# Second block MLP up-projection: one wide matmul over adjacent high and low activation halves, with a new Scalar/Vector epilogue and interleaved weight splits

A Trainium2 kernel in raw Bass, reviewed for correctness before it was run.

## The reference

~~~python
import math
import jax, jax.numpy as jnp
from jax import lax
import numpy as np
D_MODEL = 2048
BATCH = 1
SEQ = 256
DEPTH = 2
D_FOURIER = D_MODEL // 2
FOURIER_GROUPS = 8
FOURIER_GROUP_DIM = D_FOURIER // FOURIER_GROUPS
V_HEAD_DIM = 128
D_ATTN = D_MODEL // 2
N_HEADS = D_ATTN // V_HEAD_DIM
QK_NOPE_DIM = 128
QK_ROPE_DIM = 64
QK_HEAD_DIM = QK_NOPE_DIM + QK_ROPE_DIM
Q_LORA_RANK = D_MODEL // 4
KV_LORA_RANK = D_MODEL // 8
D_MIX = D_FOURIER + D_ATTN
IN_SPLITS = (D_FOURIER, D_FOURIER, Q_LORA_RANK, KV_LORA_RANK, QK_ROPE_DIM, D_ATTN)
D_IN = sum(IN_SPLITS)
ROPE_THETA = 10000.0
Q_BLOCK = 128
NORM_EPS = 1e-6
DEEPNORM_ALPHA = (2 * DEPTH) ** 0.25
DEEPNORM_BETA = (8 * DEPTH) ** -0.25
def _layernorm(x, g=None, b=None):
    xf = x.astype(jnp.float32)
    mu = jnp.mean(xf, axis=-1, keepdims=True)
    var = jnp.mean(jnp.square(xf - mu), axis=-1, keepdims=True)
    y = (xf - mu) * lax.rsqrt(var + NORM_EPS)
    if g is not None:
        y = y * g.astype(jnp.float32) + b.astype(jnp.float32)
    return y.astype(x.dtype)
def _rmsnorm(x, g):
    xf = x.astype(jnp.float32)
    y = xf * lax.rsqrt(jnp.mean(jnp.square(xf), axis=-1, keepdims=True) + NORM_EPS)
    return (y * g.astype(jnp.float32)).astype(x.dtype)
def _rope_tables(positions, dtype):
    inv_freq = ROPE_THETA ** (-jnp.arange(0, QK_ROPE_DIM, 2, dtype=jnp.float32) / QK_ROPE_DIM)
    ang = positions.astype(jnp.float32)[..., None] * inv_freq
    return jnp.cos(ang).astype(dtype), jnp.sin(ang).astype(dtype)
def _apply_rope(x, cos, sin):
    x1, x2 = jnp.split(x, 2, axis=-1)
    return jnp.concatenate([x1 * cos - x2 * sin, x2 * cos + x1 * sin], axis=-1)
def _fourier_mix(u, w_fmix):
    B, S, _ = u.shape
    ug = u.reshape(B, S, FOURIER_GROUPS, FOURIER_GROUP_DIM).astype(jnp.float32)
    f = jnp.real(jnp.fft.fftn(ug, axes=(1, 3), norm="ortho")).astype(u.dtype)
    y = jnp.einsum("bsgc,gcd->bsgd", f, w_fmix)
    return y.reshape(B, S, D_FOURIER)
def _mla_attention(q_nope, q_rope, k_nope, k_rope, v):
    B, S, H, _ = q_nope.shape
    nb = S // Q_BLOCK
    scale = 1.0 / math.sqrt(QK_HEAD_DIM)
    qn = q_nope.reshape(B, nb, Q_BLOCK, H, QK_NOPE_DIM).transpose(1, 0, 2, 3, 4)
    qr = q_rope.reshape(B, nb, Q_BLOCK, H, QK_ROPE_DIM).transpose(1, 0, 2, 3, 4)
    def block(args):
        qn_b, qr_b = args
        s = (jnp.einsum("bqhd,bkhd->bhqk", qn_b, k_nope)
             + jnp.einsum("bqhr,bkr->bhqk", qr_b, k_rope)).astype(jnp.float32) * scale
        p = jax.nn.softmax(s, axis=-1).astype(v.dtype)
        return jnp.einsum("bhqk,bkhd->bqhd", p, v)
    o = lax.map(block, (qn, qr))
    return o.transpose(1, 0, 2, 3, 4).reshape(B, S, H * V_HEAD_DIM)
def first_inputs(seed: int = 0) -> dict:
    key = jax.random.key(seed)
    ks = jax.random.split(key, 16)
    f32 = jnp.float32
    x = jax.random.normal(ks[0], (BATCH, SEQ, D_MODEL), f32)
    c = jax.random.normal(ks[1], (BATCH, D_MODEL), f32)
    offs = jax.random.randint(ks[2], (BATCH, 1), 0, SEQ, dtype=jnp.int32)
    positions = (jnp.arange(SEQ, dtype=jnp.int32)[None, :] + offs).astype(jnp.int32)
    w_ada = jax.random.normal(ks[3], (DEPTH, D_MODEL, 3 * D_MODEL), f32) * D_MODEL ** -0.5
    b_ada = 0.02 * jax.random.normal(ks[4], (DEPTH, 3 * D_MODEL), f32)
    w_in = jax.random.normal(ks[5], (DEPTH, D_MODEL, D_IN), f32) * D_MODEL ** -0.5
    q_norm = 1.0 + 0.02 * jax.random.normal(ks[6], (DEPTH, Q_LORA_RANK), f32)
    w_q_b = jax.random.normal(ks[7], (DEPTH, Q_LORA_RANK, N_HEADS * QK_HEAD_DIM), f32) * Q_LORA_RANK ** -0.5
    kv_norm = 1.0 + 0.02 * jax.random.normal(ks[8], (DEPTH, KV_LORA_RANK), f32)
    w_kv_b = jax.random.normal(ks[9], (DEPTH, KV_LORA_RANK, N_HEADS * (QK_NOPE_DIM + V_HEAD_DIM)), f32) * KV_LORA_RANK ** -0.5
    w_fmix = jax.random.normal(ks[10], (DEPTH, FOURIER_GROUPS, FOURIER_GROUP_DIM, FOURIER_GROUP_DIM), f32) * FOURIER_GROUP_DIM ** -0.5
    w_out = jax.random.normal(ks[11], (DEPTH, D_MIX, D_MODEL), f32) * (D_MIX ** -0.5 * DEEPNORM_BETA)
    ln_g = 1.0 + 0.02 * jax.random.normal(ks[12], (DEPTH, D_MODEL), f32)
    ln_b = 0.02 * jax.random.normal(ks[13], (DEPTH, D_MODEL), f32)
    return {"x": x, "c": c, "positions": positions, "w_ada": w_ada, "b_ada": b_ada,
            "w_in": w_in, "q_norm": q_norm, "w_q_b": w_q_b, "kv_norm": kv_norm,
            "w_kv_b": w_kv_b, "w_fmix": w_fmix, "w_out": w_out, "ln_g": ln_g, "ln_b": ln_b}
def first_block(x, c, positions, w_ada, b_ada, w_in, q_norm, w_q_b, kv_norm, w_kv_b,
              w_fmix, w_out, ln_g, ln_b):
    B, S, D = x.shape
    cos, sin = _rope_tables(positions, x.dtype)
    cos_q, sin_q = cos[:, :, None, :], sin[:, :, None, :]
    c_act = jax.nn.silu(c)
    split_pts = list(np.cumsum(IN_SPLITS)[:-1])
    for l in range(DEPTH):
        mod = c_act @ w_ada[l] + b_ada[l]
        shift, scale, gate = jnp.split(mod, 3, axis=-1)
        h = _layernorm(x) * (1.0 + scale[:, None, :]) + shift[:, None, :]
        p = h @ w_in[l]
        u_f, z_f, cq, ckv, k_r, z_a = jnp.split(p, split_pts, axis=-1)
        y_f = _fourier_mix(u_f, w_fmix[l]) * jax.nn.silu(z_f)
        q = (_rmsnorm(cq, q_norm[l]) @ w_q_b[l]).reshape(B, S, N_HEADS, QK_HEAD_DIM)
        q_nope, q_rope = q[..., :QK_NOPE_DIM], _apply_rope(q[..., QK_NOPE_DIM:], cos_q, sin_q)
        kv = (_rmsnorm(ckv, kv_norm[l]) @ w_kv_b[l]).reshape(B, S, N_HEADS, QK_NOPE_DIM + V_HEAD_DIM)
        k_nope, v = kv[..., :QK_NOPE_DIM], kv[..., QK_NOPE_DIM:]
        k_rope = _apply_rope(k_r, cos, sin)
        y_a = _mla_attention(q_nope, q_rope, k_nope, k_rope, v) * jax.nn.silu(z_a)
        y = jnp.concatenate([y_f, y_a], axis=-1) @ w_out[l]
        x = _layernorm(DEEPNORM_ALPHA * x + gate[:, None, :] * y, ln_g[l], ln_b[l])
    return x
DEPTH_2 = 1
N_META = 16
POOL_WIDTH = D_MODEL // 2
POOL_WINDOWS = (2, 4, 8, 16)
N_POOL_GROUPS = len(POOL_WINDOWS)
POOL_GROUP_DIM = POOL_WIDTH // N_POOL_GROUPS
CONV_WIDTH = D_MODEL // 2
CONV_KERNEL = 31
D_FF = 4 * D_MODEL
IN_COLS = POOL_WIDTH + 2 * CONV_WIDTH + 2 * D_MODEL
RMS_EPS = 1e-6
LN_EPS = 1e-5
def rms_norm(x, g):
    xf = x.astype(jnp.float32)
    y = xf * lax.rsqrt(jnp.mean(xf * xf, axis=-1, keepdims=True) + RMS_EPS)
    return (y * g.astype(jnp.float32)).astype(x.dtype)
def layer_norm(x, g, b):
    xf = x.astype(jnp.float32)
    mu = jnp.mean(xf, axis=-1, keepdims=True)
    var = jnp.mean(jnp.square(xf - mu), axis=-1, keepdims=True)
    y = (xf - mu) * lax.rsqrt(var + LN_EPS)
    return (y * g.astype(jnp.float32) + b.astype(jnp.float32)).astype(x.dtype)
def causal_multiscale_pool(z, w_grp, scale):
    B, L, _ = z.shape
    zf = z.astype(jnp.float32).reshape(B, L, N_POOL_GROUPS, POOL_GROUP_DIM)
    cs = jnp.cumsum(zf, axis=1)
    pos = jnp.arange(L)
    means = []
    for g, w in enumerate(POOL_WINDOWS):
        csg = cs[:, :, g]
        lag = jnp.pad(csg[:, : L - w], ((0, 0), (w, 0), (0, 0)))
        cnt = jnp.minimum(pos + 1, w).astype(jnp.float32)[None, :, None]
        means.append((csg - lag) / cnt)
    pooled = jnp.stack(means, axis=2)
    d = (pooled - zf).astype(z.dtype)
    y = jnp.einsum('blgc,gcd->blgd', d, w_grp).reshape(B, L, POOL_WIDTH)
    return y * scale
def conformer_conv(v, gate, w_dw, b_dw, ln_g, ln_b):
    a = v * jax.nn.sigmoid(gate)
    c = lax.conv_general_dilated(
        a, w_dw[:, None, :], window_strides=(1,),
        padding=[(CONV_KERNEL - 1, 0)],
        dimension_numbers=('NWC', 'WIO', 'NWC'),
        feature_group_count=CONV_WIDTH) + b_dw
    return jax.nn.silu(layer_norm(c, ln_g, ln_b))
def second_inputs(seed: int = 0) -> dict:
    key = jax.random.key(seed)
    ks = jax.random.split(key, 24)
    f32 = jnp.float32
    n = lambda k, shape, s: jax.random.normal(k, shape, f32) * s
    gain = lambda k, shape: 1.0 + 0.05 * jax.random.normal(k, shape, f32)
    return {
        "x": jax.random.normal(ks[0], (BATCH, SEQ, D_MODEL), f32),
        "meta": n(ks[1], (N_META, D_MODEL), 1.0),
        "g_pre_mix": gain(ks[2], (DEPTH_2, D_MODEL)),
        "w_in": n(ks[3], (DEPTH_2, D_MODEL, IN_COLS), D_MODEL ** -0.5),
        "w_pool_grp": n(ks[4], (DEPTH_2, N_POOL_GROUPS, POOL_GROUP_DIM, POOL_GROUP_DIM), POOL_GROUP_DIM ** -0.5),
        "pool_scale": gain(ks[5], (DEPTH_2, POOL_WIDTH)),
        "w_pool_out": n(ks[6], (DEPTH_2, POOL_WIDTH, D_MODEL), POOL_WIDTH ** -0.5),
        "w_dw": n(ks[7], (DEPTH_2, CONV_KERNEL, CONV_WIDTH), CONV_KERNEL ** -0.5),
        "b_dw": n(ks[8], (DEPTH_2, CONV_WIDTH), 0.02),
        "conv_ln_g": gain(ks[9], (DEPTH_2, CONV_WIDTH)),
        "conv_ln_b": n(ks[10], (DEPTH_2, CONV_WIDTH), 0.02),
        "w_conv_out": n(ks[11], (DEPTH_2, CONV_WIDTH, D_MODEL), CONV_WIDTH ** -0.5),
        "w_o": n(ks[12], (DEPTH_2, D_MODEL, D_MODEL), D_MODEL ** -0.5),
        "g_post_mix": gain(ks[13], (DEPTH_2, D_MODEL)),
        "g_pre_mlp": gain(ks[14], (DEPTH_2, D_MODEL)),
        "w_up": n(ks[15], (DEPTH_2, D_MODEL, D_FF), D_MODEL ** -0.5),
        "w_down": n(ks[16], (DEPTH_2, D_FF, D_MODEL), D_FF ** -0.5),
        "g_post_mlp": gain(ks[17], (DEPTH_2, D_MODEL)),
    }
def second_block(x, meta, g_pre_mix, w_in, w_pool_grp, pool_scale, w_pool_out,
              w_dw, b_dw, conv_ln_g, conv_ln_b, w_conv_out, w_o, g_post_mix,
              g_pre_mlp, w_up, w_down, g_post_mlp):
    B = x.shape[0]
    meta_b = jnp.broadcast_to(meta[None].astype(x.dtype), (B, N_META, D_MODEL))
    h = jnp.concatenate([meta_b, x], axis=1)
    splits = np.cumsum([POOL_WIDTH, CONV_WIDTH, CONV_WIDTH, D_MODEL]).tolist()
    for l in range(DEPTH_2):
        u = rms_norm(h, g_pre_mix[l])
        proj = u @ w_in[l]
        z_pool, v_conv, g_conv, gate_a, gate_b = jnp.split(proj, splits, axis=-1)
        y_a = causal_multiscale_pool(z_pool, w_pool_grp[l], pool_scale[l]) @ w_pool_out[l]
        y_b = conformer_conv(v_conv, g_conv, w_dw[l], b_dw[l],
                             conv_ln_g[l], conv_ln_b[l]) @ w_conv_out[l]
        m = jax.nn.sigmoid(gate_a) * y_a + jax.nn.sigmoid(gate_b) * y_b
        h = h + rms_norm(m @ w_o[l], g_post_mix[l])
        u = rms_norm(h, g_pre_mlp[l])
        f = jnp.square(jax.nn.relu(u @ w_up[l])) @ w_down[l]
        h = h + rms_norm(f, g_post_mlp[l])
    return h[:, N_META:]
def setup_inputs(seed=0):
    out = dict(first_inputs(seed))
    for name, value in second_inputs(seed + 1).items():
        if name != "x":
            out[name + "_2"] = value
    return out
def reference(
    x, c, positions, w_ada, b_ada, w_in, q_norm, w_q_b, kv_norm, w_kv_b, w_fmix, w_out, ln_g,
    ln_b, meta_2, g_pre_mix_2, w_in_2, w_pool_grp_2, pool_scale_2, w_pool_out_2, w_dw_2, b_dw_2,
    conv_ln_g_2, conv_ln_b_2, w_conv_out_2, w_o_2, g_post_mix_2, g_pre_mlp_2, w_up_2, w_down_2,
    g_post_mlp_2,
):
    x = first_block(
        x, c, positions, w_ada, b_ada, w_in, q_norm, w_q_b, kv_norm, w_kv_b, w_fmix, w_out,
        ln_g, ln_b,
    )
    return second_block(
        x, meta_2, g_pre_mix_2, w_in_2, w_pool_grp_2, pool_scale_2, w_pool_out_2, w_dw_2,
        b_dw_2, conv_ln_g_2, conv_ln_b_2, w_conv_out_2, w_o_2, g_post_mix_2, g_pre_mlp_2,
        w_up_2, w_down_2, g_post_mlp_2,
    )
_drawn_inputs = setup_inputs
def setup_inputs(seed=0):
    import zlib
    import numpy as np
    out = dict(_drawn_inputs(seed))
    spreads = {}
    factors = {'b_ada': 6.314,
     'q_norm': 8.0,
     'w_q_b': 3.469,
     'kv_norm': 8.0,
     'b_dw_2': 3.34,
     'conv_ln_b_2': 6.497}
    for name, (base, spread) in spreads.items():
        noise = np.random.default_rng([zlib.crc32(name.encode()), seed]).standard_normal(out[name].shape)
        drawn = base * np.exp(spread * noise) if base else spread * noise
        out[name] = __import__('jax').numpy.asarray(drawn.astype(out[name].dtype))
    for name, factor in factors.items():
        out[name] = (out[name] * factor).astype(out[name].dtype)
    return out
~~~

## The kernel before

This version passed the check below.

Parts that the change does not touch are left out, as marked.

~~~python
from contextlib import ExitStack, contextmanager
import numpy as np
import concourse.bass as bass
from concourse import mybir
F32 = mybir.dt.float32
F32R = mybir.dt.float32r
I32 = mybir.dt.int32
ALU = mybir.AluOpType
ACT = mybir.ActivationFunctionType
AX = mybir.AxisListType
P = 128
T = 256
META = 16
TM = T + META
D = 2048
KT = D // P
DEPTH = 2
HEADS = 8
GROUPS = 8
ROPE = 64
QT = 512 // P
CT = 256 // P
LAT = QT + CT + 1
CONV = 1024 // P
TAPS = 31
WINDOWS = (2, 4, 8, 16)
FF_BLOCKS = 8192 // D
ALPHA = (2 * DEPTH) ** 0.25
SM_SCALE = 1.0 / float(np.sqrt(192.0))
CH = 16 * P
HALF = CH // 2
RAW = 3
FIRST = 3
L_FMIX = 4 * FIRST - 1
L_Z2 = L_FMIX + 2
L_DFT = L_Z2 + 1
L_FOUR = L_DFT + 1 - 6
L_HEAD = L_FOUR + 2 * GROUPS
L_OUT = L_HEAD + 2 * HEADS
PER_LAYER = L_OUT + KT
B2_MIX = DEPTH * PER_LAYER
MIX = 5
# ... lines 43 to 46 left out
CHUNKS = B2_FF + 2 * KT * FF_BLOCKS
ADA = 3 * DEPTH * KT
ADA0 = 2 * KT
VECTORS = (("c", KT), ("b_ada", 2 * DEPTH * KT), ("q_norm", DEPTH * QT), ("kv_norm", DEPTH * CT),
# ... lines 51 to 53 left out
COL = {}
NV = 0
# ... lines 56 to 58 left out
NC_ = 2 * P + 3
BLK = 512
CW_BANKS = (2, 3, 0, 1)
ROW_BANK = {2: 7, 3: 6, 4: 7}
LEAD = (0, 2, 1, 3)
LAT_ORDER = (4, 5, 0, 1, 2, 3)
PE_ADDS = tuple(L_FOUR + i for i in (6, 8, 10, 12)) + tuple(L_HEAD + i for i in (5, 7, 9, 11, 13)) \
    + tuple(L_OUT + i for i in (1, 4, 7, 9, 11))
PE_GROW = (1, 2, 3, 4, 5, 6, 7, 8)
PE_AREA = tuple(i for i in range(len(PE_ADDS)) if i not in PE_GROW)
PE_BEFORE = {b: a for s in (PE_GROW, PE_AREA[1:]) for a, b in zip(s, s[1:])}
GATE_ADDS = 12
PE_GATE_ADDS = KT - GATE_ADDS
W_ADDS = (0, 2, 5, 6, 9, 10)
RING_ADDS = (3 * KT // 2 - 1, 11)
DVE_ADDS = sum(RING_ADDS)
ROW_ADDS = {2: GATE_ADDS, 3: GATE_ADDS + KT - 1, 4: DVE_ADDS}
R_LNG, R_LNB, R_MIX, R_MLP = 0, DEPTH, 2 * DEPTH, 2 * DEPTH + 1
# ... lines 77 to 94 left out
AHEAD = 3
# ... lines 96 to 101 left out
def u_count(l, q):
    return 6 * l + max(q - 1, 1)
class Chain:
    def __init__(self, eng, sem):
# ... lines 106 to 113 left out
        base = self.n
        with self.eng.Fori(start, end) as i:
            self.i, self.per, self.n = i, per, base - start * per
            yield i
            assert self.n == base - start * per + per, (self.n - base + start * per, per)
        self.i, self.n = None, base + per * (end - start)
def build(nc, stream, ada0, ada, vectors, rows, taps, consts, positions, x, meta, out):
    with ExitStack() as ctx:
        def sb(name, cols, dt=F32):
            return ctx.enter_context(nc.sbuf_tensor(name, [P, cols], dt))
        def sem(name):
            return ctx.enter_context(nc.semaphore(name))
        raw = sb("raw", RAW * CH)
        w_hi = sb("w_hi", 2 * CH, F32R)
        w_lo = sb("w_lo", 2 * CH, F32R)
        area = sb("area", 3 * CH)
        X = sb("X", 2 * D)
        grow = sb("grow", D)
        a_hi = sb("a_hi", KT * TM, F32R)
        a_lo = sb("a_lo", KT * TM, F32R)
        y_hi = sb("y_hi", KT * T, F32R)
        y_lo = sb("y_lo", KT * T, F32R)
        lat_hi = sb("lat_hi", (QT + CT) * T, F32R)
        lat_lo = sb("lat_lo", (QT + CT) * T, F32R)
        st = sb("st", 14 * T, F32R)
        rope = sb("rope", T)
        sc = sb("sc", 4 * T)
        ln = sb("ln", 64)
        rs = sb("rs", 2 * T)
        zs = sb("zs", T)
        th = sb("th", TM)
        vec = sb("vec", NV)
        con = sb("con", NC_)
        mod = sb("mod", 2 * DEPTH * KT)
        ones = sb("ones", P)
        csil = sb("csil", 2 * KT)
        stat, quarter = csil[:, 0:8], csil[:, 8:9]
        pos, meta_rs = th[:, 0:T].bitcast(I32), th[:, T:TM]
        mt = sc[:, 3 * T:4 * T]
        row = rs
        taps_w = rope[:, 0:TAPS * CONV]
        mu, msum = grow[:, 0:T], grow[:, T:2 * T]
        scratch = nc.dram_tensor("row_scratch", (4, D), F32, kind="Internal").ap()
        row_parts = row[0:P:32, :]
        turned_row = zs[0:KT, 0:P]
        ps = ctx.enter_context(nc.psum_tensor("ps", [P, 8 * 512], F32))
        def bank(b, a=0, n=T):
            return ps[:, b * 512 + a:b * 512 + a + n]
        def two_tiles(t, i):
            return t[:, i * 2 * TM:(i + 1) * 2 * TM].rearrange("p (k t) -> p k t", k=2)[:, :, META:TM]
        def tiles(t, k):
            return t.rearrange("p (k t) -> p k t", k=k)
        def xt(t, j, n=BLK):
            return X[:, t * D + j * BLK:t * D + j * BLK + n]
        def spare(t, e, i, k, of_y):
            w = T if of_y else TM
            return t[:, (8 * e + i) * w:(8 * e + i + k) * w].rearrange("p (k t) -> p k t", k=k)[:, :, w - T:w]
        def staged_buf(q):
# ... lines 172 to 232 left out
        pool_z, pool_a, pool_b = (sc[:, at:at + TM] for at in (0, TM, 2 * TM))
        def a_tile(t, k, lo=META, n=T):
            return t[:, bass.ds(k * TM + lo, n)]
        landed = [sem("landed0"), sem("landed1")]
# ... lines 237 to 272 left out
        y_mul, y_h, y_l = sem("y_mul"), sem("y_h"), sem("y_l")
        q_h, q_l, qr_rot = sem("q_h"), sem("q_l"), sem("qr_rot")
        v_h, v_l = sem("v_h"), sem("v_l")
        s_ps, s_max, s_exp, p_ready = sem("s_ps"), sem("s_max"), sem("s_exp"), sem("p_ready")
        s_sum = sem("s_sum")
        pt_ps, pt_h, pt_l, o_ps = sem("pt_ps"), sem("pt_h"), sem("pt_l"), sem("o_ps")
        m_sq, m_acc = sem("m_sq"), sem("m_acc")
        am_y, am_h, am_l = sem("am_y"), sem("am_h"), sem("am_l")
        cv_tanh, cv_in, cv_done = sem("cv_tanh"), sem("cv_in"), sem("cv_done")
        pl_in, pl_sum, pl_h, pl_l = sem("pl_in"), sem("pl_sum"), sem("pl_h"), sem("pl_l")
        gp_h, gp_l = sem("gp_h"), sem("gp_l")
        cm_sum = sem("cm_sum")
        cm_pre, cm_fold, cn_r = sem("cm_pre"), sem("cm_fold"), sem("cn_r")
        cm_ps, cm_cent, cm_sq, cm_acc = sem("cm_ps"), sem("cm_cent"), sem("cm_sq"), sem("cm_acc")
        cn_y, cn_tanh, cn_mul, cn_h, cn_l = (sem(n) for n in ("cn_y", "cn_tanh", "cn_mul", "cn_h", "cn_l"))
        gt_tanh, gt_done = sem("gt_tanh"), sem("gt_done")
        mm_h, mm_l = sem("mm_h"), sem("mm_l")
        wo_out, wo_sq, h_new, h_sq = (sem(n) for n in ("wo_out", "wo_sq", "h_new", "h_sq"))
        f_relu, f_sq, f_hi, f_lo, f_acc = (sem(n) for n in ("f_relu", "f_sq", "f_hi", "f_lo", "f_acc"))
        f_osq, f_mul = sem("f_osq"), sem("f_mul")
        y_out, stored = sem("y_out"), sem("stored")
        SMALL = 2 * 16
        NORM = {n: i for i, n in enumerate(("meta", "lat0", "lat1", "conv"))}
        TOK = {n: i for i, n in enumerate(("pre0", "post0", "post0b", "pre1", "pre1b", "post1", "post1b", "mix", "mixb",
                                           "wo", "wob", "out", "outb"))}
        TOK0 = {"out0": 0, "out1": 4, "wo": 8, "down": 12}
        block = ctx.enter_context(nc.Block())
        @block.sync
        def _(sp):
            sp.dma_start(vec[:, :], vectors).then_inc(vec_in, 16)
            sp.dma_start(con[:, :], consts).then_inc(con_in, 16)
            sp.dma_start(pos, positions).then_inc(small, 16)
            sp.dma_start(mt, meta).then_inc(small, 16)
            sp.dma_start(X[:, :].rearrange("p (t d) -> p t d", t=2), x.rearrange("(t p) d -> p t d", p=P))\
                .then_inc(x_in, 16)
            for c in range(3):
                sp.dma_start(ada0_slot(c), ada0[c]).then_inc(ada0_landed[c], 16)
            def load(g, par, waits):
                if waits and isinstance(g, int):
                    if g >= RAW:
                        sp.wait_ge(lo_ready, 2 * g - 2 * RAW + 2)
                    sp.wait_ge(landed[par], 8 * (g - par))
                elif waits:
                    split_before = sp.snap(sp.to_reg(2 * g - 2 * RAW + 2))
                    landed_before = sp.snap(sp.to_reg(8 * (g - par)))
                    sp.wait_ge(lo_ready, split_before)
                    sp.wait_ge(landed[par], landed_before)
                sp.dma_start(raw[:, bass.ds((g % RAW) * CH, CH)],
                             stream[bass.ds(g, 1)].rearrange("a p n -> (a p) n")).then_inc(landed[par], 16)
            early = {8: 0, 10: 1, 13: 2, 16: 3, 18: 4, 21: 5, 24: 6, 26: 7, 29: 8}
            for c in range(3, ADA0):
# ... lines 324 to 416 left out
            pool.dma_start(taps_w, taps).then_inc(taps_in, 16)
            pool.wait_ge(gt_done, 2 * AHEAD)
            row(grow[:, :], R_MIX, grow_in)
            pool.wait_ge(wo_out, 8)
            row(grow[:, :], R_MLP, grow_in)
        @block.tensor
        def _(pe):
            def mm3(o, w, a, first, last, shared=False):
                pe.matmul(o, w[1], a[0], start=first, stop=False, skip_group_check=shared)
                pe.matmul(o, w[0], a[1], start=False, stop=False, skip_group_check=shared)
                return pe.matmul(o, w[0], a[0], start=False, stop=last, skip_group_check=shared)
            def wb(par, k, n=P):
                at = par * CH + k * P
                return w_hi[:, at:at + n], w_lo[:, at:at + n]
            def a_ops(k):
                return a_tile(a_hi, k), a_tile(a_lo, k)
            def am_ops(k):
                return a_tile(a_hi, k, 0, TM), a_tile(a_lo, k, 0, TM)
            def y_ops(k):
                return y_hi[:, k * T:(k + 1) * T], y_lo[:, k * T:(k + 1) * T]
            def half(g, h):
                pe.wait_ge(lo_ready, 2 * g + h + 1)
            def blocks(par, o, ops, ks, first, last, w0=0):
                for k in ks:
                    r = mm3(o, wb(par, w0 + k), ops(k), first and k == ks[0], last and k == ks[-1])
                return r
            def chunk(g, par, o, ops):
                half(g, 0)
                blocks(par, o, ops, range(8), True, False)
                half(g, 1)
                blocks(par, o, ops, range(8, 16), False, True).then_inc(weights_used, 1)
            def turned_bank(n, q, i, t):
                return bank(turn_banks(n, q)[i // 2], i % 2 * T + t * P, P)
            def turn_token(n, q, t):
                for i in range(4):
                    if n < 3:
                        src = staged_buf(q)[:, t * BLK + i * P:t * BLK + (i + 1) * P]
# ... lines 454 to 457 left out
            def turn_tokens(n, q):
# ... lines 459 to 464 left out
                for t in range(2):
                    if n == 3:
                        pe.wait_ge(h_new, 4 * t + q + 1)
                    elif n == 0 or q >= 2:
                        pe.wait_ge(staged, 8 * n + 2 * q + t + 1)
                    else:
# ... lines 471 to 503 left out
            def fourier_weights(l, js):
                g = l * PER_LAYER + L_FMIX
                for j in js:
                    if j < 2:
                        half(g, j)
                    elif j == 2:
                        pe.wait_ge(uk_l, l + 1)
                    else:
                        pe.wait_ge(z_ready, 16 * l + 2)
                    o = mm3(bank(CW_BANKS[j], 0, 512), wb(slot_of(g), 8 + j // 2), wb(slot_of(g), 4 * (j % 2), 512),
                            True, True)
                    o.then_inc(weights_used if j == 3 else cw_ps, 1)
            def last_quarter(l):
                pieces(l, 3, 0)
                pieces(l, 3, 1)
                if l:
                    pe.wait_ge(fm_y, 2 * KT)
                else:
                    pe.wait_ge(col_in, 4)
                half(l * PER_LAYER + L_FMIX, 1)
                fourier_weights(l, range(4))
                pieces(l, 3, 2)
            def two_chunks(g, outs, ops, n, q, cs=range(2)):
                for c in cs:
                    if q % 2 == 0:
                        half(g + c, q // 2)
                    for i in range(4):
                        k = 4 * q + (i if q else LEAD[i])
                        if q == 0 and i < 3:
                            pe.wait_ge(lead_lo, 3 * (n - 2) + 2 + i)
                        elif q == 0 or k % 2 == 0:
                            pe.wait_ge(ln_lo, 8 * n + k // 2 + 1)
                        o = mm3(outs[c], wb((g + c) % 2, k), ops(k), k == 0, k == KT - 1)
                    if q == 3:
                        o.then_inc(weights_used, 1)
            def first_two(g, outs, ops, n):
                turn_first(n)
                two_chunks(g, outs, ops, n, 0)
                turn_tokens(n, 2)
                two_chunks(g, outs, ops, n, 1)
                turn_tokens(n, 3)
                two_chunks(g, outs, ops, n, 2, (0,))
                two_chunks(g, outs, ops, n, 3, (0,))
                two_chunks(g, outs, ops, n, 2, (1,))
                two_chunks(g, outs, ops, n, 3, (1,))
            def token_chunk(g, par, q, banks, ops, second_free=None):
                def products(t, kks):
                    for kk in kks:
                        o = mm3(bank(banks[t], 0, BLK), ops(4 * q + kk, t), wb(par, 4 * kk, BLK),
                                q + kk == 0, q == 3 and kk == 3)
                    return o
                half(g, 0)
                products(0, range(2))
                if second_free:
                    pe.wait_ge(v_l, second_free)
                products(1, range(2))
                half(g, 1)
                o = products(0, range(2, 4))
                if q == 3:
                    o.then_inc(first_tok, 1)
                products(1, range(2, 4)).then_inc(weights_used, 1)
            def last_chunk(g, par, q, t, banks, ops, of_y):
                spares = (y_hi, y_lo) if of_y else (a_hi, a_lo)
                for kk in range(4):
                    if t == 0 and kk % 2 == 0:
                        half(g + q, kk // 2)
                    if q % 2:
                        w = tuple(spare(s, q // 2, 2 * kk, 2, of_y) for s in spares)
# ... lines 572 to 635 left out
            pe.wait_ge(m_sq, 1)
            pe.matmul(bank(1, 0, META), ones[:, :], rs[:, 0:META], start=True, stop=True).then_inc(m_acc, 1)
            p = 0
            for c in range(ADA0):
# ... lines 640 to 658 left out
            for l in range(DEPTH):
                G = l * PER_LAYER
# ... lines 661 to 772 left out
                def head(h, first, second=False):
# ... lines 774 to 790 left out
                    half(g + 1, 1)
                    blocks(par, bank(2), a_ops, range(8, 16), False, True).then_inc(weights_used, 1)
                    pe.wait_ge(q_l, 3 * (8 * l + h) + 3)
                    if first:
# ... lines 795 to 926 left out
                for b in range(2):
                    pool_part(i, b)
                    conv_part(i, b)
            for c in range(12):
                j, q = c // 4, c % 4
                if j == 0:
                    pe.wait_ge(mm_l, 2 * q + 2)
                if q == 0 and j >= 2:
                    pe.wait_ge(wo_out, 2 * (j - 1))
                    pe.wait_ge(wo_sq, 2 * (j - 1))
                token_chunk(B2_WO + c, (B2_WO + c) % 2, q, (wo_bank(j, 0), wo_bank(j, 1)), a_tok)
            pe.wait_ge(wo_out, 4)
            pe.wait_ge(wo_sq, 4)
            for t, qs in enumerate(((0, 1, 2, 3), (0, 2, 1, 3))):
                for q in qs:
                    last_chunk(B2_WO + 12, (B2_WO + 12) % 2, q, t, (wo_bank(3, 0), wo_bank(3, 1)), a_tok, True)
            def up(f, i, b, first):
                if not first:
                    pe.wait_ge(f_relu, 16 * f + 2 * i + b - 1)
                chunk(B2_FF + 32 * f + 2 * i + b, (B2_FF + b) % 2, bank(b), a_ops)
            def down(f, first, last):
                for c in range(12 if last else 16):
                    j, q = c // 4, c % 4
                    if j == 0:
                        pe.wait_ge(f_lo, 16 * f + 4 * q + 4)
                    if q == 0 and not (first and j < 2):
                        pe.wait_ge(f_acc, 8 * f + 2 * (j - 1))
                    token_chunk(B2_FF + KT + 32 * f + c, (B2_FF + c) % 2, q, (down_bank(j, 0), down_bank(j, 1)), y_tok)
                if last:
                    pe.wait_ge(f_acc, 8 * f + 4)
                    for t, qs in enumerate(((0, 1, 2, 3), (0, 2, 1, 3))):
                        for q in qs:
                            last_chunk(B2_FF + KT + 32 * f + 12, (B2_FF + 12) % 2, q, t,
                                       (down_bank(3, 0), down_bank(3, 1)), y_tok, False)
            first_two(B2_FF, (bank(0), bank(1)), a_ops, 3)
            with pe.Fori(1, KT // 2) as i:
                for b in range(2):
                    up(0, i, b, False)
# ... lines 965 to 976 left out
        def _(ac):
            def split(g, par, slot, dft=False, used=None, halves=range(2)):
                ac.wait_ge(landed[par], 8 * (g - par) + 16)
                if not (isinstance(g, int) and g < 2):
                    ac.wait_ge(weights_used, g - 1 if used is None else used)
                for h in halves:
                    n = HALF // 2 if dft else second_half(g) if h else HALF
                    at = h * (HALF // 2 if dft else HALF)
                    to = dft_hi[:, at:at + n] if dft else w_hi[:, slot * CH + at:slot * CH + at + n]
                    ac.copy(to, raw[:, bass.ds((g % RAW) * CH + at, n)]).then_inc(hi_ready, 1)
            def after(g, base):
                split(g + 2, base % 2, slot_of(base + 2))
# ... lines 989 to 1021 left out
            def scaled(n, q, gain):
                ac.wait_ge(tr_ps, 4 * n + q + 1)
                for i in range(4):
                    m = 4 * q + (i if q else LEAD[i])
                    if q == 0 and i >= 2:
                        ac.wait_ge(lead_lo, 3 * (n - 2) + i)
                    ac.activation(a_tile(a_hi, m), turned_tile(n, m), ACT.Copy, scale=v(gain, m)).then_inc(fm_hi, 1)
            ac.wait_ge(vec_in, 16)
            ac.activation(csil[:, 0:KT], v("c", 0, KT), ACT.Tanh, scale=0.5).then_inc(c_tanh, 1)
            def take_row(r):
                ac.wait_ge(ada0_used, 4 * r + 4)
                if r:
                    ac.wait_ge(col_ps, r)
                ac.copy(row[:, :], bank(2, 0, 512)).then_inc(row_in, 1)
            def take_turned(q):
                ac.wait_ge(tr_ps, q + 1)
                ac.copy(xn(y_hi, q), bank(turn_banks(0, q)[0], 0, 4 * T)).then_inc(xn_h, 1)
            ac.wait_ge(rope_arg, 1)
            ac.activation(rope[:, :], zs[:, :], ACT.Sin).then_inc(rope_sin, 1)
# ... lines 1041 to 1062 left out
            for l in range(DEPTH):
                G = l * PER_LAYER
# ... lines 1065 to 1089 left out
                def lat_square(i):
                    if i:
                        ac.wait_ge(lat_acc, 6 * l + i)
                    ac.activation(sc[:, 2 * T:3 * T], lat_ps(LAT_ORDER[i]), ACT.Square).then_inc(lat_sq, 1)
                def gate_tanh(of):
                    ac.activation(th[:, 0:T], of, ACT.Tanh, scale=0.5).then_inc(z_tanh, 1)
                def t_part(q):
                    ac.wait_ge(t_ps, 8 * l + q + 1)
                    ac.copy(t_hi, bank(3, 0, 2 * T)).then_inc(t_h, 1)
                def y_part(t):
                    ac.wait_ge(y_mul, 16 * l + t + 1)
                    ac.copy(y_hi[:, bass.ds(t * T, T)], sc[:, 2 * T:3 * T]).then_inc(y_h, 1)
                early(10)
                ac.wait_ge(weights_used, G + 10)
                gate_tanh(bank(1))
                ac.copy(kept_hi, bank(0, 0, 2 * T)).then_inc(uk_h, 1)
                early(L_FMIX)
                ac.wait_ge(z_ready, 16 * l + 1)
# ... lines 1108 to 1110 left out
                cw(1)
                ac.copy(u_hi, lat_ps(LAT)).then_inc(u_h, 1)
                cw(2)
                cw(3)
# ... lines 1115 to 1136 left out
                t_part(2)
                ac.copy(u_hi, bank(0)).then_inc(u_h, 1)
                ac.wait_ge(weights_used, g + 2)
                ac.wait_ge(z_ready, 16 * l + 3)
# ... lines 1141 to 1144 left out
                def group(q):
                    g = G + L_FOUR + 2 * q
                    ac.wait_ge(weights_used, g + 1)
                    ac.copy(u_hi, bank(0)).then_inc(u_h, 1)
                    after(g, g)
                    y_part(q - 1)
# ... lines 1151 to 1154 left out
                def latents(tiles_):
                    for m in tiles_:
                        ac.wait_ge(lat_y, 6 * l + m + 1)
                        ac.copy(lat_hi[:, m * T:(m + 1) * T], sc[:, (m % 2) * T:(m % 2 + 1) * T]).then_inc(lat_h, 1)
                if l:
                    latents(range(3))
# ... lines 1161 to 1167 left out
                ac.wait_ge(kr_sum, l + 1)
                ac.copy(kr_hi, bank(4)).then_inc(kr_h, 1)
                y_part(GROUPS - 1)
                def turned(h):
                    ac.wait_ge(pt_ps, 8 * l + h + 1)
                    ac.copy(pt_hi, bank(3, 0, 2 * T)).then_inc(pt_h, 1)
                def take_rows(r):
                    ac.wait_ge(ada_rows, r - 1)
                    ac.copy(row[:, :], bank(ROW_BANK[r], 0, BLK)).then_inc(row_in, 1)
                def head(h, first):
                    g, g0 = G + L_HEAD + 2 * h, G + L_HEAD
                    ac.wait_ge(weights_used, g + 1)
                    ac.copy(qn_hi, bank(0)).then_inc(q_h, 1)
                    ac.copy(kn_hi, bank(1)).then_inc(q_h, 1)
                    ac.wait_ge(qr_rot, 8 * l + h + 1)
                    ac.copy(qr_hi, sc[:, 3 * T:4 * T]).then_inc(q_h, 1)
                    if h == 0:
                        ac.wait_ge(landed[(g + 2) % 2], 8 * (g + 2 - (g + 2) % 2) + 16)
                        at = (g + 2) % RAW * CH + 12 * P
                        ac.copy(row[:, :], raw[:, at:at + BLK]).then_inc(bias_in, 1)
                    after(g, g0)
                    if not first:
# ... lines 1190 to 1196 left out
                    ac.wait_ge(q_l, 3 * (8 * l + h) + 2)
                    ac.copy(vv_hi, bank(1, T)).then_inc(v_h, 1)
                    after(g + 1, g0 + 1)
                    if not first:
# ... lines 1201 to 1265 left out
            def mix_tile(j, par, first):
# ... lines 1267 to 1269 left out
                ac.wait_ge(weights_used, g + 2)
                ac.activation(th[:, :], bank(1, 0, TM), ACT.Tanh, scale=0.5).then_inc(cv_tanh, 1)
                after(g + 1, p0 + 1)
                ac.wait_ge(weights_used, g + 3)
                if not first:
                    ac.wait_ge(pl_sum, j)
                ac.copy(pool_z, bank(2, 0, TM)).then_inc(pl_in, 1)
                after(g + 2, p0)
                for b in range(2):
# ... lines 1279 to 1281 left out
                    if b == 0:
                        after(g + 3, p0 + 1)
                        ac.wait_ge(pl_sum, j + 1)
                        ac.copy(y_hi[:, bass.ds(j * T, T)], zs[:, :]).then_inc(pl_h, 1)
                    else:
                        after(g + 4, p0)
# ... lines 1288 to 1296 left out
            def squared(i):
# ... lines 1298 to 1300 left out
                ac.activation(sc[:, (i % 2) * 2 * T:(i % 2 + 1) * 2 * T], conv_out[:, 2 * i * T:(2 * i + 2) * T],
                              ACT.Square).then_inc(cm_sq, 1)
            def gate_b(i, b):
                g = gate_chunk(i, b)
# ... lines 1305 to 1372 left out
            def wo_square(j, t):
# ... lines 1374 to 1377 left out
                if j:
                    ac.wait_ge(wo_sq, 2 * j + t - 1)
                ac.activation(sc[:, t * BLK:(t + 1) * BLK], bank(wo_bank(j, t), 0, BLK), ACT.Square,
                              accum_out=sums(t, j, 1)).then_inc(wo_sq, 1)
            ac.activation(stat[:, 0:1], ones[:, 0:1], ACT.Sqrt)
# ... lines 1383 to 1387 left out
            last_split(B2_WO + 12, 1, True, B2_WO)
            wo_square(2, 0)
            wo_square(2, 1)
            last_split(B2_WO + 12, 2, True, B2_WO)
            last_split(B2_WO + 12, 3, True, B2_WO)
            wo_square(3, 0)
            root("wo", 0, 1e-6, scale=1.0 / D)
            for c in range(2):
                split(B2_FF + c, (B2_FF + c) % 2, slot_of(B2_FF + c), used=B2_FF - 3 + c)
            wo_square(3, 1)
            root("wob", 1, 1e-6, scale=1.0 / D)
            for q in range(4):
                scaled(3, q, "g_pre_mlp")
            def up(f, i, b, first):
                m = 16 * f + 2 * i + b
                g = B2_FF + 32 * f + 2 * i + b
                ac.wait_ge(weights_used, g + 1)
                if not first:
                    ac.wait_ge(f_lo, m - 1)
                elif b == 0:
                    split(g + 2, g % 2, slot_of(g), halves=(0,))
                ac.activation(sc[:, b * T:(b + 1) * T], bank(b), ACT.Relu).then_inc(f_relu, 1)
                ac.wait_ge(f_relu, m + 1)
                ac.activation(y_hi[:, bass.ds((2 * i + b) * T, T)], sc[:, b * T:(b + 1) * T], ACT.Square)\
                    .then_inc(f_hi, 1)
                if first and b == 0:
                    split(g + 2, g % 2, slot_of(g), halves=(1,))
                else:
                    after(g, B2_FF + b)
            def down(f, last=False):
                for c in range(11 if last else 16):
                    g = B2_FF + KT + 32 * f + c
                    ac.wait_ge(weights_used, g + 1)
                    after(g, B2_FF + c)
                    if last and c % 4 == 3:
                        square_f(c // 4, 0)
                        square_f(c // 4, 1)
                if last:
                    g = B2_FF + KT + 32 * f
                    last_split(g + 12, 1, False, g)
                    square_f(2, 0)
                    square_f(2, 1)
                    last_split(g + 12, 2, False, g)
                    last_split(g + 12, 3, False, g)
            def square_f(j, t):
                ac.wait_ge(f_acc, 8 * (FF_BLOCKS - 1) + 2 * j + t + 1)
                if j:
                    ac.wait_ge(f_osq, 2 * j + t - 1)
                ac.activation(sc[:, t * BLK:(t + 1) * BLK], wide[:, t * D + j * BLK:t * D + (j + 1) * BLK], ACT.Square,
                              accum_out=sums(t, j, 1)).then_inc(f_osq, 1)
            for b in range(2):
                up(0, 0, b, True)
                ac.activation(wide[:, b * D:(b + 1) * D], X[:, b * D:(b + 1) * D], ACT.Square,
                              accum_out=var(b)).then_inc(h_sq, 1)
            with ac.Fori(1, KT // 2) as i:
# ... lines 1443 to 1460 left out
        def _(ve):
            own = Chain(ve, dve)
            def split(g, slot, dft=False, halves=range(2)):
                for h in halves:
                    ve.wait_ge(hi_ready, 2 * g + h + 1)
# ... lines 1466 to 1490 left out
            def add_ada(n, par, prev, first=0):
# ... lines 1492 to 1494 left out
                if first:
                    if first > 2:
                        ve.wait_ge(ada_rows, first - 2)
                    ve.tensor_scalar(ada_acc, chunk, c, None, ALU.mult).then_inc(ada_step, 1)
                else:
                    ve.wait_ge(ada_step, prev)
# ... lines 1501 to 1532 left out
            def split_modulated(n, i):
                pair = staged_buf(i // 2)[:, (i % 2) * 2 * T:(i % 2 + 1) * 2 * T]
                if n and i == 0:
                    ve.wait_ge(fm_y, KT * n + 1)
                    own.link(ve.tensor_copy(a_tile(a_hi, 0), pair[:, 0:T]))
                    sub_hi(a_tile(a_lo, 0), pair[:, 0:T], a_tile(a_hi, 0)).then_inc(lead_lo, 1)
                    ve.wait_ge(fm_y, KT * n + 2)
                    ve.tensor_copy(a_tile(a_hi, 1), pair[:, T:2 * T]).then_inc(fm_hi, 1)
                    ve.wait_ge(fm_hi, 8 * n + 1)
                    sub_hi(a_tile(a_lo, 1), pair[:, T:2 * T], a_tile(a_hi, 1)).then_inc(ln_lo, 1)
                    return
                ve.wait_ge(fm_y, KT * n + 2 * i + 2)
                if n == 0:
# ... lines 1546 to 1549 left out
                    own.link(o)
                ve.tensor_copy(two_tiles(a_hi, i), tiles(pair, 2)).then_inc(fm_hi, 1)
                ve.wait_ge(fm_hi, 8 * n + i + 1)
                sub_hi(two_tiles(a_lo, i), tiles(pair, 2), two_tiles(a_hi, i)).then_inc(ln_lo, 1)
            def split_scaled_first(n, gain):
                for i, m in enumerate(LEAD):
# ... lines 1556 to 1608 left out
            ve.tensor_scalar(ang[:, :], ang[:, :], float(np.float32(3.1415925)), float(np.float32(-3.1415925)),
                             ALU.min, ALU.max).then_inc(rope_arg, 1)
            ve.wait_ge(x_in, 16)
            for t in range(2):
# ... lines 1613 to 1617 left out
            def take_turned(q):
                ve.wait_ge(xn_h, q + 1)
                sub_hi(xn(y_lo, q), bank(turn_banks(0, q)[0], 0, 4 * T), xn(y_hi, q)).then_inc(xn_l, 1)
            ve.wait_ge(tok_var, TOK["pre0"] + 1)
            invert("pre0", 0, 2)
# ... lines 1623 to 1660 left out
            for l in range(DEPTH):
                G = l * PER_LAYER
# ... lines 1663 to 2005 left out
            for j in range(CONV):
# ... lines 2007 to 2023 left out
                s = slice(j * T, (j + 1) * T)
                sub_hi(y_lo[:, s], zs[:, :], y_hi[:, s]).then_inc(pl_l, 1)
                taps(j, 16, 24)
                after(g + 4, g)
# ... lines 2028 to 2031 left out
            def pooled():
                ve.wait_ge(gp_h, CONV)
                for m in range(CONV):
                    s = slice((CONV + m) * T, (CONV + m + 1) * T)
                    ve.scalar_tensor_tensor(out=y_lo[:, s], in0=grp_ps(m), scalar=v("pool_scale", m),
                                            in1=y_hi[:, s].bitcast(F32), op0=ALU.mult, op1=ALU.subtract).then_inc(gp_l, 1)
            def square_sum(i):
                ve.wait_ge(cm_sq, i + 1)
# ... lines 2040 to 2044 left out
            def conv_lo(p):
                s = slice(2 * p * T, (2 * p + 2) * T)
                ve.wait_ge(cn_h, p + 1)
                ve.scalar_tensor_tensor(out=y_lo[:, s], in0=conv_pair(p), scalar=0.5, in1=y_hi[:, s].bitcast(F32),
                                        op0=ALU.mult, op1=ALU.subtract).then_inc(cn_l, 1)
            def ahead_split(s, halves=range(2)):
                split(B2_GATE + s, slot_of(B2_GATE + s), halves=halves)
            ve.wait_ge(cv_done, CONV)
# ... lines 2053 to 2145 left out
            for j in range(4):
                h_block(0, j)
            split(B2_FF, slot_of(B2_FF))
            split(B2_FF + 1, slot_of(B2_FF + 1))
            ve.wait_ge(wo_sq, 8)
            total("wob", 1)
            wo_block(3, 1)
            ve.wait_ge(wo_out, 8)
            invert("wob", 1)
            for j in range(3):
                h_block(1, j)
            split_scaled_first(3, "g_pre_mlp")
            h_block(1, 3)
            for i in range(2, KT // 2):
                split_scaled(3, i, "g_pre_mlp")
            def up(f, i, b, first=False):
                m = 16 * f + 2 * i + b
                g = B2_FF + 32 * f + 2 * i + b
                r, s = sc[:, b * T:(b + 1) * T], sc[:, (2 + b) * T:(3 + b) * T]
                if first:
                    split(g + 2, slot_of(g), halves=(0,))
                ve.wait_ge(f_relu, m + 1)
                ve.tensor_tensor(s, r, r, ALU.mult).then_inc(f_sq, 1)
                ve.wait_ge(f_sq, m + 1)
                ve.wait_ge(f_hi, m + 1)
                at = bass.ds((2 * i + b) * T, T)
                sub_hi(y_lo[:, at], s, y_hi[:, at]).then_inc(f_lo, 1)
                if first:
                    split(g + 2, slot_of(g), halves=(1,))
                else:
                    after(g, B2_FF + b)
            def down_block(f, j, t):
                if t:
                    ve.wait_ge(weights_used, B2_FF + KT + 32 * f + 4 * j + 4)
                else:
                    ve.wait_ge(first_tok, TOK0["down"] + 4 * f + j + 1)
                o = wide[:, t * D + j * BLK:t * D + (j + 1) * BLK]
                p_ = bank(down_bank(j, t), 0, BLK)
                if isinstance(f, int) and f == 0:
                    ve.tensor_copy(o, p_).then_inc(f_acc, 1)
                else:
                    ve.wait_ge(f_acc, 8 * f + 2 * j + t - 7)
                    ve.tensor_tensor(o, o, p_, ALU.add).then_inc(f_acc, 1)
            def down(f, last=False):
                for c in range(11 if last else 16):
                    after(B2_FF + KT + 32 * f + c, B2_FF + c)
                    if c % 4 == 3:
                        down_block(f, c // 4, 0)
                        down_block(f, c // 4, 1)
                        if last and c > 3:
                            for t in range(2):
                                scale_f(c // 4 - 1, t)
                if last:
                    g = B2_FF + KT + 32 * f + 12
                    last_split(g, 1, False)
                    for t in range(2):
# ... lines 2202 to 2305 left out
def kernel(**i):
# ... lines 2307 to 2336 left out
    for name, a in arrays.items():
        arrays[name] = a = np.ascontiguousarray(a)
        aps[name] = nc.dram_tensor(f"in_{name}", a.shape, mybir.dt.from_np(a.dtype), kind="ExternalInput").ap()
    out = nc.dram_tensor("out", (T, D), F32, kind="ExternalOutput").ap()
# ... lines 2341 to 2345 left out
~~~

## The change

The up-projection used three 256-column matmuls per weight tile. The change puts `a_hi` and `a_lo` in one tensor, so a single 512-column matmul streams both against `w_hi`, and a second 256-column matmul adds `w_lo * a_hi`. The Scalar engine copies the second half of the bank out. The Vector engine adds the first half and forms relu squared with one `scalar_tensor_tensor`, and each engine places the two halves of the next weight split around the steps where it would wait for the other.

~~~diff
--- before.py
+++ after.py
@@ -128,10 +128,10 @@
         w_lo = sb("w_lo", 2 * CH, F32R)
         area = sb("area", 3 * CH)
         X = sb("X", 2 * D)
         grow = sb("grow", D)
-        a_hi = sb("a_hi", KT * TM, F32R)
-        a_lo = sb("a_lo", KT * TM, F32R)
+        a_both = sb("a", 2 * KT * TM, F32R)
+        a_hi, a_lo = a_both[:, 0:KT * TM], a_both[:, KT * TM:2 * KT * TM]
         y_hi = sb("y_hi", KT * T, F32R)
         y_lo = sb("y_lo", KT * T, F32R)
         lat_hi = sb("lat_hi", (QT + CT) * T, F32R)
         lat_lo = sb("lat_lo", (QT + CT) * T, F32R)
@@ -287,9 +287,9 @@
         cn_y, cn_tanh, cn_mul, cn_h, cn_l = (sem(n) for n in ("cn_y", "cn_tanh", "cn_mul", "cn_h", "cn_l"))
         gt_tanh, gt_done = sem("gt_tanh"), sem("gt_done")
         mm_h, mm_l = sem("mm_h"), sem("mm_l")
         wo_out, wo_sq, h_new, h_sq = (sem(n) for n in ("wo_out", "wo_sq", "h_new", "h_sq"))
-        f_relu, f_sq, f_hi, f_lo, f_acc = (sem(n) for n in ("f_relu", "f_sq", "f_hi", "f_lo", "f_acc"))
+        f_half, f_sum, f_sq, f_hi, f_lo, f_acc = (sem(n) for n in ("f_half", "f_sum", "f_sq", "f_hi", "f_lo", "f_acc"))
         f_osq, f_mul = sem("f_osq"), sem("f_mul")
         y_out, stored = sem("y_out"), sem("stored")
         SMALL = 2 * 16
         NORM = {n: i for i, n in enumerate(("meta", "lat0", "lat1", "conv"))}
@@ -431,8 +431,12 @@
             def a_ops(k):
                 return a_tile(a_hi, k), a_tile(a_lo, k)
             def am_ops(k):
                 return a_tile(a_hi, k, 0, TM), a_tile(a_lo, k, 0, TM)
+            def mm_halves(b, w, k, first, last):
+                both = tiles(a_both[:, :], 2)[:, :, k * TM + META:(k + 1) * TM]
+                pe.matmul(tiles(bank(b, 0, 2 * T), 2), w[0], both, start=first, stop=False)
+                return pe.matmul(bank(b), w[1], a_tile(a_hi, k), start=False, stop=last)
             def y_ops(k):
                 return y_hi[:, k * T:(k + 1) * T], y_lo[:, k * T:(k + 1) * T]
             def half(g, h):
                 pe.wait_ge(lo_ready, 2 * g + h + 1)
@@ -532,9 +536,12 @@
                         if q == 0 and i < 3:
                             pe.wait_ge(lead_lo, 3 * (n - 2) + 2 + i)
                         elif q == 0 or k % 2 == 0:
                             pe.wait_ge(ln_lo, 8 * n + k // 2 + 1)
-                        o = mm3(outs[c], wb((g + c) % 2, k), ops(k), k == 0, k == KT - 1)
+                        if n == 3:
+                            o = mm_halves(c, wb((g + c) % 2, k), k, k == 0, k == KT - 1)
+                        else:
+                            o = mm3(outs[c], wb((g + c) % 2, k), ops(k), k == 0, k == KT - 1)
                     if q == 3:
                         o.then_inc(weights_used, 1)
             def first_two(g, outs, ops, n):
                 turn_first(n)
@@ -941,10 +948,17 @@
                 for q in qs:
                     last_chunk(B2_WO + 12, (B2_WO + 12) % 2, q, t, (wo_bank(3, 0), wo_bank(3, 1)), a_tok, True)
             def up(f, i, b, first):
                 if not first:
-                    pe.wait_ge(f_relu, 16 * f + 2 * i + b - 1)
-                chunk(B2_FF + 32 * f + 2 * i + b, (B2_FF + b) % 2, bank(b), a_ops)
+                    pe.wait_ge(f_sum, 16 * f + 2 * i + b - 1)
+                g = B2_FF + 32 * f + 2 * i + b
+                half(g, 0)
+                for k in range(8):
+                    mm_halves(b, wb((B2_FF + b) % 2, k), k, k == 0, False)
+                half(g, 1)
+                for k in range(8, KT):
+                    o = mm_halves(b, wb((B2_FF + b) % 2, k), k, False, k == KT - 1)
+                o.then_inc(weights_used, 1)
             def down(f, first, last):
                 for c in range(12 if last else 16):
                     j, q = c // 4, c % 4
                     if j == 0:
@@ -1402,19 +1416,14 @@
                 m = 16 * f + 2 * i + b
                 g = B2_FF + 32 * f + 2 * i + b
                 ac.wait_ge(weights_used, g + 1)
                 if not first:
-                    ac.wait_ge(f_lo, m - 1)
-                elif b == 0:
-                    split(g + 2, g % 2, slot_of(g), halves=(0,))
-                ac.activation(sc[:, b * T:(b + 1) * T], bank(b), ACT.Relu).then_inc(f_relu, 1)
-                ac.wait_ge(f_relu, m + 1)
-                ac.activation(y_hi[:, bass.ds((2 * i + b) * T, T)], sc[:, b * T:(b + 1) * T], ACT.Square)\
-                    .then_inc(f_hi, 1)
-                if first and b == 0:
-                    split(g + 2, g % 2, slot_of(g), halves=(1,))
-                else:
-                    after(g, B2_FF + b)
+                    ac.wait_ge(f_sq, m - 1)
+                ac.copy(sc[:, b * T:(b + 1) * T], bank(b, T)).then_inc(f_half, 1)
+                split(g + 2, b % 2, slot_of(B2_FF + b), halves=(0,))
+                ac.wait_ge(f_sq, m + 1)
+                ac.copy(y_hi[:, bass.ds((2 * i + b) * T, T)], sc[:, (2 + b) * T:(3 + b) * T]).then_inc(f_hi, 1)
+                split(g + 2, b % 2, slot_of(B2_FF + b), halves=(1,))
             def down(f, last=False):
                 for c in range(11 if last else 16):
                     g = B2_FF + KT + 32 * f + c
                     ac.wait_ge(weights_used, g + 1)
@@ -2161,20 +2170,18 @@
             def up(f, i, b, first=False):
                 m = 16 * f + 2 * i + b
                 g = B2_FF + 32 * f + 2 * i + b
                 r, s = sc[:, b * T:(b + 1) * T], sc[:, (2 + b) * T:(3 + b) * T]
-                if first:
-                    split(g + 2, slot_of(g), halves=(0,))
-                ve.wait_ge(f_relu, m + 1)
-                ve.tensor_tensor(s, r, r, ALU.mult).then_inc(f_sq, 1)
+                ve.wait_ge(f_half, m + 1)
+                ve.tensor_tensor(r, bank(b), r, ALU.add).then_inc(f_sum, 1)
+                ve.wait_ge(f_sum, m + 1)
+                ve.scalar_tensor_tensor(out=s, in0=r, scalar=0.0, in1=r, op0=ALU.max, op1=ALU.mult).then_inc(f_sq, 1)
+                split(g + 2, slot_of(B2_FF + b), halves=(0,))
                 ve.wait_ge(f_sq, m + 1)
                 ve.wait_ge(f_hi, m + 1)
                 at = bass.ds((2 * i + b) * T, T)
                 sub_hi(y_lo[:, at], s, y_hi[:, at]).then_inc(f_lo, 1)
-                if first:
-                    split(g + 2, slot_of(g), halves=(1,))
-                else:
-                    after(g, B2_FF + b)
+                split(g + 2, slot_of(B2_FF + b), halves=(1,))
             def down_block(f, j, t):
                 if t:
                     ve.wait_ge(weights_used, B2_FF + KT + 32 * f + 4 * j + 4)
                 else:
~~~

## The check

The check is the build for the chip, then a run in the instruction-level simulator with its race detector on. The run must end, and the outputs must be finite and agree with the reference within bounds. The ways it can end:

A. it passes
B. a data race: two accesses to the same memory (SBUF, PSUM or DRAM) that nothing orders, a PSUM bank conflict among them
C. a semaphore race: a wait that different increments can meet, or an increment or clear that is not ordered with a wait and can change what the wait sees
D. deadlock or hang: instructions wait on each other for ever, whether the build finds the cycle, the simulator stops, or the run times out
E. NaN or inf turns up in an output or on the way
F. wrong values: finite, but they differ from the reference by more than the check allows
G. a read of memory that was never written or still holds another tile's data, or an access out of bounds
H. the build refuses the kernel: no space, an operand or instruction that the hardware rules do not allow, or a check of the builder such as low-precision accumulation
I. the chip stops the program with an error

## The review, before the run

**PSUM arithmetic, safe.** At k = 0 `mm_halves` writes all 512 columns of bank b with `start`. The narrow matmul then adds `w_lo*a_hi` to columns 0..255, whose written bits are set. Columns 256..511 hold `w_hi*a_lo`, and the sum of the two halves equals the old `mm3`. The `both` view selects columns `k*TM+META..(k+1)*TM` of each half, so its shapes match the output. `stop` is set only on the narrow matmul, so a group check kept per column rather than per bank could object.

**Bank reuse, safe.** ACT reads `bank(b, T)` after `weights_used >= g+1`. DVE reads `bank(b)` after `f_half >= m+1`, so the two never read one bank together. PE refills after `f_sum >= m-1`, which covers DVE directly and ACT through `f_half`.

**sc and y buffers, safe.**
- ACT overwrites r for m after `f_sq >= m-1`, when the square of m-2 has read it.
- DVE waits `f_sum` before squaring and `f_sq` before `sub_hi`.
- ACT reads s after `f_sq >= m+1`. DVE waits `f_hi >= m+1` before going on to overwrite s two trips later.
- `max(r,0)*r` is relu squared.

**Cycle between ACT and DVE, none found.** ACT signals `f_half` and half 0 of the split, then waits for `f_sq`. DVE signals `f_sq` before it waits for `hi_ready`. Each chunk still gives two increments of `hi_ready` and two of `lo_ready`.

**Slicing, safe.** `a_hi` and `a_lo` are now slices rather than tensors. The code already indexes a slice (`stat`), and the total size is unchanged.

**Least trusted: the landing wait in ACT's `up`.** The old `after(g, B2_FF + b)` passed `base % 2`, which is `(B2_FF + b) % 2`. The new call is `split(g + 2, b % 2, slot_of(B2_FF + b), ...)`. Inside `split`, `par` picks the semaphore: `ac.wait_ge(landed[par], 8 * (g - par) + 16)`. This works only when `par` is the chunk's own parity, so `B2_FF` must be even.

The definition of `B2_FF` is not shown, but its value can be counted:
- L_FMIX = 11, L_DFT = 14, L_FOUR = 9, L_HEAD = 25, L_OUT = 41, PER_LAYER = 57, so B2_MIX = 114.
- The mix phase takes MIX*CONV = 40 chunks: v, g and z, and one 16-tile gate.
- `w_pool_grp` is 16 tiles of 128x128, which is one chunk.
- The other gate takes 16 chunks, and the pool and conv output weights take 8 each, which makes 32.
- `w_o` takes 16.
- The total is 114+40+1+32+16 = 203, which is odd.

With 203, the first trip splits chunk 205 with par 0. It waits for `landed[0] >= 8*205+16 = 1656`. Chunk 204 brings that semaphore to 1648 and chunk 206 to 1664, so the wait is for chunk 206. Chunk 205 signals `landed[1]`, which ACT has not waited on for that load.

The load of 206 waits only for `lo_ready >= 408` and `landed[0] >= 1648`, so it does not order the landing of 205 either. The Trainium skill's page on DMA says two DMAs on one queue are not ordered in completion, and only the full semaphore count shows that data landed. ACT's copy from `raw`, and DVE's low split behind it, are therefore unordered with the DMA that writes chunk 205.

It should not hang. Chunk g'+1 may load once chunk g'-2 is split, and that is already done on every trip. The last such chunk, 317, lies inside the 331 of the stream. Later trips are covered by the previous trip's wait, but the first split of each FF block (205, 237, ...) is exposed. Values would probably still be right, because the older load normally lands first.

If the count is wrong and `B2_FF` is even, the call is harmless and little else stands against the change.

A 21%, B 58%, C 6%, D 5%, E 1%, F 2%, G 1%, H 5%, I 1%

Forecast: B

## The result

The version failed with a semaphore race.

~~~text
SemaphoreRace: Activation (I-12483) waits for semaphore $100 landed0 >= 1656, which can be met part-way through SP (I-346) (incremented it to 1664): on hardware the wait may pass before all of it has landed.
~~~

## The repair

A later version passed the same check. Against the failing version:

~~~diff
--- before.py
+++ after.py
@@ -1413,22 +1413,22 @@
             for q in range(4):
                 scaled(3, q, "g_pre_mlp")
             def up(f, i, b, first):
                 m = 16 * f + 2 * i + b
                 g = B2_FF + 32 * f + 2 * i + b
                 ac.wait_ge(weights_used, g + 1)
                 if not first:
                     ac.wait_ge(f_sq, m - 1)
                 ac.copy(sc[:, b * T:(b + 1) * T], bank(b, T)).then_inc(f_half, 1)
-                split(g + 2, b % 2, slot_of(B2_FF + b), halves=(0,))
+                split(g + 2, (B2_FF + b) % 2, slot_of(B2_FF + b), halves=(0,))
                 ac.wait_ge(f_sq, m + 1)
                 ac.copy(y_hi[:, bass.ds((2 * i + b) * T, T)], sc[:, (2 + b) * T:(3 + b) * T]).then_inc(f_hi, 1)
-                split(g + 2, b % 2, slot_of(B2_FF + b), halves=(1,))
+                split(g + 2, (B2_FF + b) % 2, slot_of(B2_FF + b), halves=(1,))
             def down(f, last=False):
                 for c in range(11 if last else 16):
                     g = B2_FF + KT + 32 * f + c
                     ac.wait_ge(weights_used, g + 1)
                     after(g, B2_FF + c)
                     if last and c % 4 == 3:
                         square_f(c // 4, 0)
                         square_f(c // 4, 1)
                 if last:
~~~

## Why

**The fault.** Two new lines in ACT's `up` pass the wrong parity:

- `split(g + 2, b % 2, slot_of(B2_FF + b), halves=(0,))`
- the same call with `halves=(1,)`

`split` uses its second argument both to choose the semaphore and to compute the value: `ac.wait_ge(landed[par], 8 * (g - par) + 16)`. That is correct only if `par` is the parity of the chunk being split. The replaced code met this condition. `after(g, B2_FF + b)` passed `base % 2` with `base = B2_FF + b`, and the special first split passed `g % 2`.

**The arithmetic.** The loader waits `landed[par] >= 8 * (g - par)` and then adds 16. The semaphores therefore rest at these values:

- `landed[0]`: 1648 after chunk 204, 1664 after chunk 206.
- `landed[1]`: 1648 after chunk 205, 1664 after chunk 207.

The message names `landed0 >= 1656`. Setting `8 * g + 16 = 1656` with parity 0 gives chunk 205, an odd chunk. Parity 0 comes from `b = 0`, where `g + 2 = B2_FF + 32 * f + 2 * i + 2`, so `B2_FF` is odd. The review's count of 203 puts the wait in the first call, `up(0, 0, b, True)` with `b = 0`. The definition of `B2_FF` is left out above, so 203 itself is a count; its oddness follows from the message.

The value 1656 lies halfway between two resting values. It is met while chunk 206's DMA is carrying `landed0` from 1648 to 1664, after eight of sixteen increments. That is the tool's sentence exactly. The wait also does not observe chunk 205's own semaphore at all.

The other calls have the same defect. With `b = 1` the first trip splits chunk 206 and waits `landed[1] >= 1656`, part-way through chunk 207. Each later trip adds 16 to both the waits and the resting values, so every wait stays eight short of a full count.

**The repair.** It replaces `b % 2` with `(B2_FF + b) % 2` in both calls. Chunk 205 then waits `landed[1] >= 8 * 204 + 16 = 1648`, the value reached when that chunk has landed in full. The next load on `landed[1]`, chunk 207, is issued only once the semaphore has reached 1648, so no later DMA can meet the wait part-way. This is a cure: ACT now waits on the DMA that wrote the bytes it copies. DVE's low split runs behind `hi_ready`, so it is covered too.

The repair changes nothing else. `a_both`, `mm_halves`, `f_half`, `f_sum`, the DVE epilogue and `slot_of(B2_FF + b)` all stay, and the repaired version passed.

**Not settled.** The message does not say which of the two `split` calls with `b = 0` issued I-12483, since both wait for `landed[0] >= 1656`. It is also not shown whether the detector would have reported a data race on `raw`, or what values the failing version would have produced.

## On a chip

It could do harm: the Trainium skill's page on DMA says that only the full count of 16 shows that all data has landed, and the wait can pass after eight engines' increments from chunk 206. By that page's strong ordering those eight have also finished chunk 205, but the other engines' share of chunk 205 may still be in flight, so `w_hi` and `w_lo` could take stale weights from the ring slot. No chip run is shown, and the older load may often land in time.

## The review in hindsight

The review named the cause: the line, the odd `B2_FF`, and the value 1656 between 1648 and 1664. It then chose B and gave C 6%.

The step that went wrong is "Chunk 204 brings that semaphore to 1648 and chunk 206 to 1664, so the wait is for chunk 206." That treats 1656 as the completion of chunk 206. It is only eight of the DMA's sixteen increments, so the wait itself is ill-formed before any read of `raw` is considered. The numbers already written down gave the test: 1656 is not a multiple of 16, while every resting value of `landed` is. That is a wait met part-way through an increment, which belongs under C. The missing order on the bytes comes from the same wrong parity.

A second flaw comes from the same assumption. "Later trips are covered by the previous trip's wait" does not hold. Before the first `b = 1` call splits chunk 206, the previous wait on `landed[0]` has seen only half of that chunk's increments. Every `up` call is exposed, beyond the first split of each block that the review named.

## What to carry to other kernels

When a helper takes a parity that selects both a semaphore and a wait value, recompute both at every rewritten call, with the real base offset added to the loop index. A local `b % 2` equals the chunk's parity only if the base is even. Then compare each DMA wait value with the values the semaphore rests at. One that falls between two of them can pass before a transfer has landed, which the checker reported here as a semaphore race.
